# A change to a kernel

A Trainium2 kernel in raw Bass. Each change is traced through the code before it is run; then its result is given, and at the end why.

## The inputs

From the reference program:

~~~python
D_MODEL = 1024
BATCH = 1
SEQ = 512
DEPTH = 2
CTX_LEN = 256
GRID_W = 64
MIX_WIDTH = D_MODEL
GLA_HEADS = 4
GLA_DV = MIX_WIDTH // 2 // GLA_HEADS
GLA_DK = GLA_DV // 2
GLA_RANK = 16
GLA_TAU = 16.0
GLA_CHUNK = 64
GLA_K_W = GLA_HEADS * GLA_DK
GLA_V_W = GLA_HEADS * GLA_DV
FOURIER_GROUPS = 4
FOURIER_WIDTH = MIX_WIDTH // 4
CONV_GROUPS = 4
CONV_WIDTH = MIX_WIDTH - GLA_V_W - FOURIER_WIDTH
CONV_K = 3
FFN_HIDDEN = -(-8 * D_MODEL // (3 * 256)) * 256
RMS_EPS = 1e-6
N_MOD = 6
STATE_COLS = GLA_K_W + GLA_V_W + 2 * GLA_RANK
IN_COLS = STATE_COLS + GLA_K_W + GLA_V_W + FOURIER_WIDTH + 3 * CONV_WIDTH
STATE_SPLITS = [GLA_K_W, GLA_K_W + GLA_V_W, GLA_K_W + GLA_V_W + GLA_RANK]
kernel_name = "hybrid_gla_fourier_conv_dit_block"
_drawn_inputs = setup_inputs
def setup_inputs(seed: int = 0) -> dict:
    key = jax.random.key(seed)
    ks = jax.random.split(key, 24)
    f32 = jnp.float32
    D = D_MODEL
    def nrm(k, shape, scale):
        return jax.random.normal(k, shape, f32) * scale
    def gain(k, shape):
        return 1.0 + 0.05 * jax.random.normal(k, shape, f32)
    return {
        "x": nrm(ks[0], (BATCH, SEQ, D), 1.0),
        "c": nrm(ks[1], (BATCH, D), 1.0),
        "ctx": nrm(ks[2], (BATCH, CTX_LEN, D), 1.0),
        "c_ctx": nrm(ks[3], (D,), 1.0),
        "w_mod": nrm(ks[4], (DEPTH, D, N_MOD * D), 0.5 * D ** -0.5),
        "b_mod": nrm(ks[5], (DEPTH, N_MOD * D), 0.02),
        "g_mix_pre": gain(ks[6], (DEPTH, D)),
        "g_mix_post": gain(ks[7], (DEPTH, D)),
        "g_ffn_pre": gain(ks[8], (DEPTH, D)),
        "g_ffn_post": gain(ks[9], (DEPTH, D)),
        "w_in": nrm(ks[10], (DEPTH, D, IN_COLS), D ** -0.5),
        "w_dec_f": nrm(ks[11], (DEPTH, GLA_RANK, GLA_K_W), GLA_RANK ** -0.5),
        "b_dec_f": nrm(ks[12], (DEPTH, GLA_K_W), 0.1),
        "w_dec_b": nrm(ks[13], (DEPTH, GLA_RANK, GLA_K_W), GLA_RANK ** -0.5),
        "b_dec_b": nrm(ks[14], (DEPTH, GLA_K_W), 0.1),
        "gla_norm_w": gain(ks[15], (DEPTH, GLA_V_W)),
        "conv_w": nrm(ks[16], (DEPTH, CONV_K, CONV_WIDTH), CONV_K ** -0.5),
        "conv_b": nrm(ks[17], (DEPTH, CONV_WIDTH), 0.02),
        "w_out": nrm(ks[18], (DEPTH, MIX_WIDTH, D), MIX_WIDTH ** -0.5),
        "w_ffn_in": nrm(ks[19], (DEPTH, D, 2 * FFN_HIDDEN), D ** -0.5),
        "w_ffn_out": nrm(ks[20], (DEPTH, FFN_HIDDEN, D), FFN_HIDDEN ** -0.5),
    }
def setup_inputs(seed=0):
    import zlib
    import numpy as np
    out = dict(_drawn_inputs(seed))
    spreads = {}
    factors = {'ctx': 2.79,
     'c_ctx': 4.06,
     'g_mix_post': 3.214,
     'g_ffn_post': 3.18,
     'b_dec_f': 4.914,
     'b_dec_b': 4.862,
     'gla_norm_w': 5.357,
     'conv_b': 8.0}
    for name, (base, spread) in spreads.items():
        noise = np.random.default_rng([zlib.crc32(name.encode()), seed]).standard_normal(out[name].shape)
        drawn = base * np.exp(spread * noise) if base else spread * noise
        out[name] = __import__('jax').numpy.asarray(drawn.astype(out[name].dtype))
    for name, factor in factors.items():
        out[name] = (out[name] * factor).astype(out[name].dtype)
    return out
~~~

## The kernel

This version passes the check below. Parts that the changes do not touch are left out, as marked.

~~~python
import itertools
from contextlib import ExitStack
import numpy as np
import concourse.bass as bass
from concourse import mybir
from concourse.alu_op_type import AluOpType as ALU
F32 = mybir.dt.float32
F32R = mybir.dt.float32r
I32 = mybir.dt.int32
ACT = mybir.ActivationFunctionType
P = 128
DEPTH, D, SEQ, CTX = 2, 1024, 512, 256
TOK = SEQ + CTX
KT = D // P
TT_ALL, TT_LAT = TOK // P, SEQ // P
HEADS, DK, DV, RANK, CHUNK = 4, 64, 128, 16, 64
HID = 2816 // P
BLOCKS = (8, 8, 6)
EPS = 1e-6
LN_SET = "natural_log_exp_and_others"
KW, VW, FW = HEADS * DK, HEADS * DV, 256
C_LR = KW + VW
C_Q = C_LR + 2 * RANK
C_R = C_Q + KW
C_F = C_R + VW
C_B, C_C, C_U = C_F + FW, C_F + 2 * FW, C_F + 3 * FW
W_IN = ([("lr", 0, C_LR)] + [("k", j, j * P) for j in range(2)] + [("v", j, KW + j * P) for j in range(4)]
        + [("r", j, C_R + j * P) for j in range(4)] + [("q", j, C_Q + j * P) for j in range(2)]
        + [("f", j, C_F + j * P) for j in range(2)] + [("c", j, C_C + j * P) for j in range(2)]
        + [("u", j, C_U + j * P) for j in range(2)] + [("b", j, C_B + j * P) for j in range(2)])
STATE_NAMES = ("lr", "k", "v")
RAW, RING = 2, 4
STEPS = [(0, 4), (1, 5), (0, 5), (1, 4), (0, 0), (1, 3), (0, 1), (1, 2), (0, 2), (1, 1), (0, 3), (1, 0)]
GROUPS, MW = 3, 2048
DOTS = {0: dict([(x, 3) for x in range(4, 8)] + [(x, 2) for x in range(8, 18)]),
        1: dict([(x, 2) for x in range(4, 8)] + [(x, 1) for x in range(8, 16)])}
DOT_GROUPS = {0: (1, 2), 1: (1,)}
X_PIECES = 2
PB, PG, PCW, PCB, PGN, PCOLS = 0, 48, 80, 86, 88, 92
FAST = 4
HALF = TOK // 2
LOW_P, LOW_S = (0, 1, 2, 5, 6), (3, 4)
WHOLE = {0: (1, 1), 1: (1, 2), 6: (2, 2)}
READ_ACT, READ_DVE = (0, 3), (1, 2, 4, 5, 6)
def fast_pairs(b):
    first = sum(BLOCKS[:b])
    return range(max(first, FAST), first + BLOCKS[b])
def normal_pairs(L, b):
    first = sum(BLOCKS[:b])
    return range(first, min(first + BLOCKS[b], FAST) if L == 0 else first + BLOCKS[b])
def tiles_of(L):
    return (4, 5, 0, 1, 2, 3) if L == 0 else (0, 1, 2, 3)
def build_order():
    modk = lambda L, g, ks: order.extend(("modk", L, g, k) for k in ks)
    order = [("pos", 0)]
    order += [("sq", 0, 0, 0, k) for k in range(KT)] + [("rstd", 0, 0, 0)]
# ... lines 57 to 62 left out
    def tail(L, w):
        nxt = (L, 1) if w == 0 else (L + 1, 0)
        more = nxt[0] < DEPTH
        late = lambda m: order.append(("late", L, w, m))
        piece = lambda *ks: modk(1, w, () if w else ks)
        def steps(kind, s, ks):
            if kind == "res":
                order.extend(("res", L, w, s, k) for k in ks)
            elif more:
                order.extend((kind,) + nxt + (s, k) for k in ks)
        def take(m):
            order.append(("take", L, w, m))
        def ahead(m):
            if (L, w) == (0, 0) or m < RING:
                order.append(("ahead", L, w, m))
# ... lines 78 to 167 left out
    for L in range(DEPTH):
# ... lines 169 to 223 left out
ORDER = build_order()
def chunks_of(e):
    kind, L = e[0], e[1]
# ... lines 227 to 243 left out
def tokens(L, name=None):
    return TOK if L == 0 or name in STATE_NAMES else SEQ
def segments(T):
    return [(0, SEQ, 0)] + ([(SEQ, TOK, 1)] if T > SEQ else [])
def in_banks(T):
    return [(0, HALF, 0), (HALF, TOK, 512)] if T > SEQ else [(0, T, 0)]
def parts(e):
    both = e[1] == 0 or (e[0] in ("sq", "rstd", "nrm") and e[2] == 0)
    return [(0, SEQ, 0), (SEQ, TOK, 1)] if both else [(0, SEQ // 2, 0), (SEQ // 2, SEQ, 0)]
def sums_before(L, w):
    return KT * (4 * L + 2 * w)
def span(e):
    return parts(e)[e[3]]
FOUR_UNITS = ("N1", "N0", "G0", "G1")
FULL = ("z", "turn", "suffix", "dstate", "four", "gate", "score", "o", "msq", "mean")
class Plan:
    def __init__(self):
        self.n0, self.full, self.before, self.acc = {}, {}, {}, {}
# ... lines 262 to 326 left out
    def tile_turn(L, tt):
        return tiles_of(L).index(tt) % 2
PLAN = Plan()
PIECES = [e for e in ORDER if e[0] == "modk"]
PIECE = {e: i for i, e in enumerate(PIECES)}
MTURN = {e: i + 1 for i, e in enumerate(x for x in ORDER if x[0] == "mturn")}
COEF = {e: i + 1 for i, e in enumerate(x for x in ORDER if x[0] in ("mturn", "mcoef"))}
TILES = [e for e in ORDER if e[0] == "dot"]
TILE = {e: i for i, e in enumerate(TILES)}
L0_TILES = sum(DOTS[0].values())
LOW_V = (0, 3, 5, 7)
SQ, NRM, RES = ({e: i + 1 for i, e in enumerate(x for x in ORDER if x[0] == kind)} for kind in ("sq", "nrm", "res"))
YN = {e: i + 1 for i, e in enumerate(x for x in ORDER if x[:4] == ("res", 1, 1, 1) and x[4] % 2)}
IN_PSUM = (("rstd", 0, 0, 0), ("mean", 0, 0, 0), ("mean", 0, 1, 0), ("mean", 1, 0, 0), ("mean", 1, 0, 1), ("mean", 1, 1, 0), ("mean", 1, 1, 1),
           ("rstd", 0, 1, 0), ("rstd", 1, 0, 0), ("rstd", 1, 1, 0))
RSTD = {e: i + 1 for i, e in enumerate(x for x in ORDER if x[0] in ("mean", "rstd"))}
LOWS = {e: i + 1 for own in (True, False)
        for i, e in enumerate(x for x in ORDER if x[0] == "nrm" and (x[4] in LOW_V) == own)}
def before_pre(e):
    return ("res",) + ((e[1], 0) if e[2] else (e[1] - 1, 1)) + e[3:]
HALF_SEQ, HALF_CTX = SEQ // 2 + 2, CTX // 2 + 2
def width(c):
    if c[0] == "dft":
        return 2 * HALF_SEQ if c[1] < 4 else 4 * HALF_CTX
    return c[4] * P if c[0] == "fout" else 1024
X_KEPT = (64, 160)
X_BACK = {(0, 0): 32, (0, 1): 64, (1, 0): 96}
CHUNKS = [c for e in ORDER for c in chunks_of(e)]
WIDTH = [width(c) for c in CHUNKS]
N_CHUNKS = PLAN.total
TWICE = {(0, 1): PLAN.n0[("ffn_out", 0, 2)], (1, 0): PLAN.n0[("wout", 1)], (1, 1): PLAN.n0[("ffn_out", 1, 2)]}
KEPT = {n + RING + j: (L, j) for (L, _), n in TWICE.items() for j in range(4)}
FIRST_FFN = PLAN.n0[("ffn_in", 0, 0, 0)]
def replaced(n):
    return n - 2 * RING if n - RING in KEPT else n - RING
def apart(p):
    return PIECES[p][:3] == ("modk", 1, 2) and 2 <= PIECES[p][3] < 6
def piece_before(p):
    if apart(p):
        return PLAN.n0[("wout", 1)] + KT
    if PIECES[p][:3] == ("modk", 1, 2) and PIECES[p][3] >= 6:
        return PLAN.n0[("wout", 1)] + KT
    if PIECES[p][1:3] == (1, 0) and PIECES[p][3] < 2:
        return PLAN.n0[("proj", 0, 19)] + RAW + RING - 1
    if PIECES[p][1:3] == (1, 2) and PIECES[p][3] < 2:
        return PLAN.n0[("proj", 1, 17)] + RAW + RING - 1
    if PIECES[p][1:] == (1, 0, 7):
        return PLAN.n0[("late", 0, 0, 0)] + 11
    return PLAN.n0[PIECES[p - 2]] + RAW + RING - 1
def tile_before(t):
    L = TILES[t][1]
    if t - (L0_TILES if L else 0) < 2:
        return PLAN.n0[("proj", 1, 0)] + RING if L else PLAN.n0[("proj", 0, 1)] + RAW + RING - 1
    return PLAN.n0[TILES[t - 2]] + RAW + RING - 1
def bass_hybrid_block(nc: bass.Bass, stream, pairs, modw, modv, vecs, xT, pos_row, pos_col, cols, wdec, masks, mats, wide, x_keep, out):
    with ExitStack() as ctx:
        def sb(name, shape, dt=F32, stack=None):
            return (stack or ctx).enter_context(nc.sbuf_tensor(name, shape, dt))
        def sem(name):
            return ctx.enter_context(nc.semaphore(name))
        first = ExitStack()
        with first:
            raw0 = sb("raw0", [P, KT - 2, MW], stack=first)
        h_hi = sb("h_hi", [P, KT, TOK], F32R)
        h_lo = sb("h_lo", [P, KT, TOK], F32R)
        raw = sb("raw", [P, RAW, 1024])
        ring_high, ring_low, pieces_t = ExitStack(), ExitStack(), ExitStack()
        with ring_high:
            w_hi = sb("w_hi", [P, RING, 1024], F32R, stack=ring_high)
# ... lines 396 to 414 left out
        with kept_t:
            kept_m = sb("kept_m", [P, 4, 4, 256], F32R, stack=kept_t)
        mraw = sb("mraw", [P, 2, MW])
        mrow = sb("mrow", [P, 512])
        modT = sb("modT", [P, 48, 2])
# ... lines 420 to 462 left out
        with mix:
            kT = sb("kT", [P, 2, TOK], stack=mix)
            qT = sb("qT", [P, 2, TOK], stack=mix)
            ktok = sb("ktok", [P, TT_ALL, KW], stack=mix)
            vtok = sb("vtok", [P, TT_ALL, VW], stack=mix)
            ls = sb("ls", [P, TT_ALL, 2 * KW], stack=mix)
            S = sb("S", [P, 2, 12, 2, DV], stack=mix)
            r_s = sb("r_s", [P, 4, TOK], stack=mix)
            early, late = ExitStack(), ExitStack()
            with early:
                lrT = sb("lrT", [97, TOK], stack=early)
                eu = sb("eu", [P, 2, KW], stack=early)
                vst = sb("vst", [P, 2, TOK], stack=early)
                zs = sb("zs", [P, 2, 2 * KW], stack=early)
                cgz = sb("cgz", [P, 2, TOK], stack=early)
                bg = sb("bg", [P, 2, TOK], stack=early)
            uF = vst
            fy = ktok[:, :, :].rearrange("p (c a) b -> p c (a b)", c=2)
            cv = zs[:, :, :].rearrange("p a b -> p (a b)")[:, 0:TOK]
            with late:
                E = sb("E", [P, 2, 3, 2, 2, P], stack=late)
                Pm = sb("Pm", [P, 2, 2, 2, 2, P], stack=late)
                osq = sb("osq", [P, 4 * P], stack=late)
                rb = sb("rb", [P, 2, 4, P], stack=late)
        def ps(name, n):
            return ctx.enter_context(nc.psum_tensor(name, [P, n], F32))
        A = [ps("A0", 1024), ps("A1", 1024)]
        N = ps("N", 1024)
        G = [ps("G0", 512), ps("G1", 512)]
        first_in = [sem(f"first_in{j}") for j in range(KT - 2)]
        apart_in = [sem(f"apart_in{j}") for j in range(4)]
        mod_in, mod_used = [sem(f"mod_in{j}") for j in range(2)], sem("mod_used")
        vec_in, vec_silu = sem("vec_in"), sem("vec_silu")
        tile_in, tile_used = [sem(f"tile_in{j}") for j in range(2)], sem("tile_used")
        raw_in = [sem(f"raw_in{j}") for j in range(RAW)]
        hi_done, lo_done, chunk_used = sem("hi_done"), sem("lo_done"), sem("chunk_used")
        free = {u: sem(f"free_{u}") for u in ("A0", "A1", "N0", "N1", "G0", "G1")}
        full = {k: sem(f"full_{k}") for k in FULL}
        one_in, ident_in = sem("one_in"), sem("ident_in")
        par_in, consts_in, x_in, ctx_in, wd_in = (
            sem("par_in"), sem("consts_in"), sem("x_in"), sem("ctx_in"), sem("wd_in"))
        x_kept, x_back, out_sent = sem("x_kept"), sem("x_back"), sem("out_sent")
        eps_set = sem("eps_set")
        csil_zero, csil_ready = sem("csil_zero"), sem("csil_ready")
        lr_ones = sem("lr_ones")
        zneg_ready, zln_ready, ku_ready = sem("zneg_ready"), sem("zln_ready"), sem("ku_ready")
        ab_hi, four_f, four_hi, four_lo = sem("ab_hi"), sem("four_f"), sem("four_hi"), sem("four_lo")
        conv_f, conv_hi, conv_ready = sem("conv_f"), sem("conv_hi"), sem("conv_ready")
        qk_ready, r_scaled = sem("qk_ready"), sem("r_scaled")
# ... lines 512 to 526 left out
        def col(L, at, n=1):
            return par[:, L * PCOLS + at:L * PCOLS + at + n]
        def turn(L, tt):
            return tiles_of(L).index(tt) % 2
        def nth(L, tt):
            return 6 * L + tiles_of(L).index(tt)
        def chunk_at(n):
            if n in KEPT:
                own, j = KEPT[n]
                if own == 0 and j >= 2:
                    return [kept_m[:, 2 * (j - 2) + i, 0:WIDTH[n] // 256, :] for i in range(2)]
                hi, lo = (h_hi, h_lo) if j < 2 else (y_ctx, x_ctx)
                return [t[:, 4 * (j % 2):4 * (j % 2) + WIDTH[n] // 256, SEQ:TOK] for t in (hi, lo)]
            return w_hi[:, n % RING, 0:WIDTH[n]], w_lo[:, n % RING, 0:WIDTH[n]]
        def like_chunk(n, t):
            return t.rearrange("p (a b) -> p a b", b=256) if n in KEPT else t
        def out_banks(j, T):
            return A[j][:, :].rearrange("p (b t) -> p b t", b=2)[:, :, 0:HALF] if T > SEQ else A[j][:, 0:T]
        def by_bank(t, T):
            return t.rearrange("p (b t) -> p b t", b=2) if T > SEQ else t
        def k_tile(n, k):
            if n in KEPT:
                return [t[:, k // 2, k % 2 * P:k % 2 * P + P] for t in chunk_at(n)]
            return [t[:, k * P:(k + 1) * P] for t in chunk_at(n)]
        def lo_wait(eng, n):
            eng.wait_ge(lo_done, n + 1)
        def read_out(eng, e):
            for u, before in PLAN.before[e]:
                eng.wait_ge(free[u], before + 1)
        def proj(L, name, j):
            return ("proj", L, [w[:2] for w in W_IN].index((name, j)))
        def h_wait(eng, L, w, s, k):
            e = ("nrm", L, w, s, k)
            eng.wait_ge(hlo_ready_v if k in LOW_V else hlo_ready_p, LOWS[e])
        def unit_of(e):
            u = PLAN.before[e][0][0]
            return G[int(u[1])][:, :] if u[0] == "G" else N[:, 512 * int(u[1]):512 * int(u[1]) + 512]
        def sum_bank(e):
            at = PLAN.before[e if e[0] == "mean" else ("sq",) + e[1:4] + (0,)][0][0]
            t0, t1, _ = span(e)
            return {"N0": N[:, 0:t1 - t0], "N1": N[:, 512:512 + t1 - t0], "G0": G[0][:, 0:t1 - t0],
                    "G1": G[1][:, 0:t1 - t0]}[at]
        def rstd_at(e):
            t0, t1, _ = span(e)
            return sum_bank(e) if e in IN_PSUM else rstd[:, t0:t1]
        def sq_at(e):
            s, k = e[3:]
            at = 256 * (1 + k // 2 % 2)
            return sqs[k % 2][:, at:at + CTX] if s else sqs[k % 2][:, 0:span(e)[1]]
        def scaled(e, j):
            t0, t1, _ = span(e)
            return ((N, G[1]) if e[3] else A)[j % 2][:, 0:t1 - t0]
        affine = {k: (N[:, 0:SEQ], A[1][:, 0:SEQ])[i % 2] for i, k in enumerate(LOW_V)}
        def affine_at(e):
            t0, t1, _ = span(e)
            return affine[e[4]][:, 0:t1 - t0] if ("rstd",) + e[1:4] in IN_PSUM and e[4] in LOW_V else y[:, e[4], t0:t1]
        def tile_at(t):
            return mraw[:, 0, 1024 * (t % 2):1024 * (t % 2) + 1024]
        def vec_at(v):
            return mraw[:, 1, 1024 * v:1024 * v + 1024]
        def piece_at(p):
            if apart(p):
                return piece_apart[PIECES[p][3] - 2]
            return raw0[:, p - 2, :] if 2 <= p < KT else mraw[:, p % 2, :]
        def piece_in(p):
            if apart(p):
                return apart_in[PIECES[p][3] - 2], 16
            if 2 <= p < KT:
                return first_in[p - 2], 16
            return mod_in[p % 2], 16 * (1 + sum(1 for q in range(p % 2, p, 2) if not apart(q) and not 2 <= q < KT))
        def o_at(b, h):
            pr, hp = divmod(h, 2)
            return A[b][:, hp * 512 + pr * P:hp * 512 + (pr + 1) * P]
        def o_all(b, mean):
            return A[b][:, :].rearrange("p (q m r) -> p q m r", q=2, m=2)[:, :, mean, :]
        def halves_of(L, ch):
            for t0, n, at in ((0, SEQ, 0), (SEQ, CTX, HALF_SEQ))[:1 if L else 2]:
                yield fy[:, ch, t0:t0 + n // 2 + 1], A[ch][:, at:at + n // 2 + 1]
                yield fy[:, ch, t0 + n - 1:t0 + n // 2:-1], A[ch][:, 512 + at + 1:512 + at + n // 2]
        def chunk_kind(n):
            return CHUNKS[n][0]
        def y_all(h, tt):
            return h[:, 0:4, tt * P:(tt + 1) * P].rearrange("p (r q) t -> p q r t", q=2)
        def quarter(t):
            return t.rearrange("p (k t) -> p k t", k=4)
        ring_f = lambda q, pos: f_weight(w_sum, q, pos)
        x_flat = x[:, :, :].rearrange("p a b -> p (a b)")
        m_flat = mraw[:, :, :].rearrange("p a b -> p (a b)")
        H4 = 4 * HALF
        T_hi, T_lo = {1: t1_hi, 2: t2_hi, 3: t3_hi, 4: t4_hi}, {1: t1_lo, 2: t2_lo, 3: t3_lo, 4: t4_lo}
        T_f = {1: quarter(t1_f[:, :, :].rearrange("p a b -> p (a b)")), 2: quarter(x_flat[:, H4:2 * H4]),
               3: quarter(x_flat[:, 3 * H4:4 * H4]), 4: quarter(m_flat[:, H4:2 * H4])}
        def y_block(k2, t2):
            return y[:, 4 * k2:4 * k2 + 4, HALF * t2:HALF * t2 + HALF]
        def h_block(k2, t2):
            return [t[:, 4 * k2:4 * k2 + 4, HALF * t2:HALF * t2 + HALF] for t in (h_hi, h_lo)]
        def t_block(j):
            return [t[j] for t in (T_hi, T_lo)]
        def n_out(b):
            return PLAN.n0[("ffn_out", 0, b)]
        def ring_half(q, pos):
            b = block_of(q)
            h = (2 * (n_out(b) % RING) + pos) % (2 * RING)
            return h // 2, slice(h % 2 * 512, h % 2 * 512 + 512)
        def f_weight(t, q, pos):
            s, cols = ring_half(q, pos)
            return t[:, s, cols]
        def A_raw(q, i, j):
            if q % 2 == 0:
                return raw[:, i - 1, 512 * (j - 1):512 * j]
            if i == 1:
                return m_flat[:, 2 * H4 + 512 * (j - 1):2 * H4 + 512 * j]
            return f_weight((w_place, w_sum)[j - 1], q, 7)
        BANKS = [N[:, 0:HALF], N[:, 512:512 + HALF], G[0][:, 0:HALF], G[1][:, 0:HALF],
                 A[0][:, 0:HALF], A[0][:, 512:512 + HALF], A[1][:, 0:HALF], A[1][:, 512:512 + HALF]]
        BANK_UNIT = ("N0", "N1", "G0", "G1", "A0", "A0", "A1", "A1")
        def block_of(q):
            return next(b for b in range(len(BLOCKS)) if q + FAST in fast_pairs(b))
        def in_block(q, pos):
            return 7 * (q + FAST - fast_pairs(block_of(q))[0]) + pos
        def bank(q, pos):
            return BANKS[in_block(q, pos) % 8]
        def readers(b, units):
            last = fast_pairs(b)[-1] - FAST
            uses = [(q, pos) for q in (last - 1, last) for pos in range(7)][-8:]
            uses = [u for u in uses if BANK_UNIT[in_block(*u) % 8] in units]
            return max([got(*u) for u in uses if u[1] in READ_ACT], default=0), max([summed(*u) for u in uses if u[1] in READ_DVE], default=0)
        def got(q, pos):
            return 2 * q + READ_ACT.index(pos) + 1
        def summed(q, pos):
            return 5 * q + READ_DVE.index(pos) + 1
# ... lines 658 to 661 left out
        def _(sp):
            sp.dma_start(par[:, :], cols).then_inc(par_in, 16)
            sp.dma_start(one_d[:, :], wide[:, 256:384]).then_inc(one_in, 16)
            def piece(p):
                if apart(p):
                    sp.wait_ge(ylo_ready, 6 + len(tiles_of(1)))
                elif p >= KT:
                    sp.wait_ge(tile_used, L0_TILES if PIECES[p][2] == 0 else len(TILES))
                    sp.wait_ge(mod_used, max(q for q in range(p) if q % 2 == p % 2 and not apart(q) and not 2 <= q < KT) + 1)
                sp.dma_start(piece_at(p), modw[p]).then_inc(piece_in(p)[0], 16)
# ... lines 672 to 679 left out
            def pair_read(q):
                sp.wait_ge(f_lo, 5 * (q + 1))
                sp.wait_ge(sums_ready, 4 * (q + 1))
            def pair(q):
                if q > 1:
                    pair_read(q - 2)
                if q % 2 == 0:
                    for j in range(2):
                        sp.dma_start(raw[:, j, :], pairs[q, :, j, :]).then_inc(pair_in[0], 16)
                else:
                    if q == 1:
                        sp.wait_ge(mod_used, PIECE[("modk", 1, 0, KT - 1)] + 1)
                    sp.dma_start(m_flat[:, 2 * H4:2 * H4 + 1024], pairs[q, :, 0, :]).then_inc(pair_in[1], 16)
                    for j in (1, 2):
                        sp.dma_start(A_raw(q, 2, j), pairs[q, :, 1, 512 * (j - 1):512 * j]).then_inc(pair_in[1], 16)
            def tile(t):
                if t in (0, L0_TILES):
                    if t:
                        sp.wait_ge(chunk_used, TWICE[0, 1] + KT)
                    sp.wait_ge(mod_used, PIECE[("modk", 1 if t else 0, 0, KT - 1)] + 1)
                    nv = 1 if t else 2
                    sp.dma_start(mraw[:, 1, 0:1024 * nv], vecs[:, 0:1024 * nv].to_broadcast([P, 1024 * nv])).then_inc(vec_in, 16)
                if t > 1:
                    sp.wait_ge(tile_used, t - 1)
                sp.dma_start(tile_at(t), modv[t]).then_inc(tile_in[t % 2], 16)
            p, t = KT, 0
            for n in range(N_CHUNKS):
                while t < len(TILES) and tile_before(t) <= n:
                    tile(t)
                    t += 1
                while p < len(PIECES) and piece_before(p) <= n:
                    piece(p)
                    p += 1
                for b in range(len(BLOCKS)):
                    if n == n_out(b):
                        sp.wait_ge(lo_done, n)
                        for m in fast_pairs(b):
                            if m == fast_pairs(b)[1]:
                                sp.wait_ge(chunk_used, n)
                            pair(m - FAST)
                        pair_read(fast_pairs(b)[-2] - FAST)
                if n == FIRST_FFN + RING + 1:
                    sp.wait_ge(xnew_ready, KT + RES[("res", 0, 0, 1, KT - 1)])
                    for s in range(0, KT, 4):
                        sp.dma_start(x_keep[:, s:s + 4, :], x[:, s:s + 4, :]).then_inc(x_kept, 16)
                if n == RAW:
                    sp.wait_ge(xnew_ready, KT)
                    sp.wait_ge(ctx_in, 16)
                    for k in range(0, KT, 2):
                        sp.dma_start(x_keep[:, k:k + 2, :], x[:, k:k + 2, :]).then_inc(x_kept, 16)
                if n >= RAW:
                    sp.wait_ge(lo_done, n - RAW + 1)
                sp.dma_start(raw[:, n % RAW, 0:WIDTH[n]], stream[n, :, 0:WIDTH[n]]).then_inc(raw_in[n % RAW], 16)
                if n == RING - 1:
                    sp.dma_start(wd[:, :], wdec[:, 0, :]).then_inc(wd_in, 16)
# ... lines 735 to 737 left out
        def _(pool):
            done = [0]
            pool.wait_ge(coef_step, 1)
            def low(n, i=None):
                at = n + 1
                pool.wait_ge(hi_done, at if i is None else 4 * i + at)
                hi, lo = chunk_at(n)
                pool.tensor_tensor(lo, like_chunk(n, raw[:, n % RAW, 0:WIDTH[n]]), hi.bitcast(F32),
                                   ALU.subtract).then_inc(lo_done, 1)
# ... lines 747 to 759 left out
            for e in ORDER:
                if e[0] == "res" and e in YN:
                    low_until(N_CHUNKS)
                    k, (t0, t1, _) = e[4], span(e)
                    pool.wait_ge(rstd_copied, 1)
                    pool.tensor_tensor(y[:, k, t0:t1], y[:, k, t0:t1], rstd[:, t0:t1], ALU.mult).then_inc(yn_ready, 1)
                if e[0] == "fold":
                    low_until(PLAN.n0[("wout", e[1])])
                    T = tokens(e[1])
# ... lines 769 to 791 left out
        def _(pe):
            def unit_free(e):
                for u, before in PLAN.before[e]:
                    if before:
                        pe.wait_ge(free[u], before)
            def split_matmul(dst, n, ranges, k, src, first, last):
                (wh, wl), (hi, lo) = k_tile(n, k), src
                for a, b, p in ((wh, hi, 0), (wh, lo, 1), (wl, hi, 2)):
                    for t0, t1, at in ranges:
                        m = pe.matmul(dst[:, at:at + t1 - t0], a, b[:, k, t0:t1], start=(first and p == 0),
                                      stop=(last and p == 2))
                return m
            def project(dst, n, ranges, src, K=KT, ready=None, first=0):
                for i in range(K):
                    k = (first + i) % K
                    if ready:
                        ready(k)
                    m = split_matmul(dst, n, ranges, k, src, i == 0, i == K - 1)
                return m
            def modulate(e):
                _, L, g, k = e
                p, dst = PIECE[e], G[0]
                unit_free(e)
                if p == 0:
                    pe.wait_ge(csil_ready, 1)
                pe.wait_ge(*piece_in(p))
                for j in range(4):
                    mm = pe.matmul(dst[32 * j:32 * j + 32, 0:512], csil[:, k, :], piece_at(p)[:, 512 * j:512 * j + 512],
                                   start=(k == 0), stop=(k == KT - 1))
                mm.then_inc(mod_used, 1)
            def own_part(e, s):
                t0, t1, _ = parts(e)[s]
                return [(t0, t1, t0)]
            H = (h_hi, h_lo)
            for e in ORDER:
# ... lines 827 to 844 left out
                elif kind == "head":
# ... lines 846 to 857 left out
                    if e == ("head", 0, 0, 1, 0):
                        pe.wait_ge(h_whole, len(LOW_V))
                    m = project(dst, n, own_part(("nrm",) + pre, s), H, ready=lambda k: h_wait(pe, *pre, s, k))
                    if s == len(parts(("nrm",) + pre)) - 1:
                        m.then_inc(chunk_used, 1)
# ... lines 863 to 994 left out
                    def ready(k):
                        if k == 0:
                            pe.wait_ge(ylo_ready, 6 * L + len(tiles_of(L)))
# ... lines 998 to 1010 left out
                    def ffn_chunk(j, i=None):
                        pe.wait_ge(lo_done, (0 if i is None else 4 * i) + (n0 + j + 1))
                        pe.wait_ge(free[f"A{j % 2}"], (0 if i is None else 2 * i) + (PLAN.acc[e][j % 2] + j // 2))
                        project(A[j % 2], n0 + j, in_banks(tokens(L)), H).then_inc(chunk_used, 1)
# ... lines 1015 to 1055 left out
                    def ready(k):
                        if k == BLOCKS[e[2]] - 1:
                            pe.wait_ge(g_ready, last)
                    def out_chunk(j, i=None):
                        pe.wait_ge(lo_done, (0 if i is None else 4 * i) + (n0 + j + 1))
                        pe.wait_ge(free[f"A{j % 2}"], (0 if i is None else 2 * i) + (PLAN.acc[e][j % 2] + j // 2))
                        if L == 0 and j < 2:
                            taken, added = readers(e[2], ("A0",) if j == 0 else BANK_UNIT)
                            pe.wait_ge(f_got, taken)
                            pe.wait_ge(f_sum, added)
                        project(A[j % 2], n0 + j, ranges, (g_hi, g_lo), K=BLOCKS[e[2]],
                                ready=ready).then_inc(half_done if e[2] == 2 else chunk_used, 1)
# ... lines 1068 to 1093 left out
        def _(act):
            steps = [0]
            def link(ins):
                steps[0] += 1
                ins.then_inc(act_step, 1)
                act.wait_ge(act_step, steps[0])
            def high(n, i=None, per=4, width=None):
                if n >= N_CHUNKS:
                    return
                r = 16 * (n // RAW + 1)
                act.wait_ge(raw_in[n % RAW], r if i is None else (16 * per // RAW) * i + r)
                width = width or (WIDTH[n] if i is None else 1024)
                src = raw[:, n % RAW, 0:width]
# ... lines 1107 to 1134 left out
            def fast_hi(q, pos):
                if pos in WHOLE:
                    act.wait_ge(pair_in[q % 2], (32, 48)[q % 2] * (q // 2 + 1))
                else:
                    act.wait_ge(sums_ready, 4 * q + {3: 2, 2: 2, 4: 3, 5: 4}[pos])
                src = A_raw(q, *WHOLE[pos]) if pos in WHOLE else ring_f(q, pos)
                act.activation(f_weight(w_hi, q, pos), src, ACT.Copy).then_inc(f_hi, 1)
            def first_hi(b, step):
                act.wait_ge(chunk_used, n_out(b) - 3 + step)
                for pos in ((0, 1), (2, 3), (4, 5), (6,))[step]:
                    fast_hi(fast_pairs(b)[0] - FAST, pos)
# ... lines 1146 to 1192 left out
            for e in ORDER:
# ... lines 1194 to 1205 left out
                elif kind == "proj":
                    name, j, _ = W_IN[e[2]]
                    T = tokens(L, name)
# ... lines 1209 to 1214 left out
                    if L == 0 and (name, j) == ("b", 0):
                        act.wait_ge(tile_used, L0_TILES)
                    if name == "u":
                        high(n0 + RING)
# ... lines 1219 to 1242 left out
                elif kind == "z":
# ... lines 1244 to 1246 left out
                    link(act.activation(zs[:, b, :], zs[:, b, :], ACT.Exp))
                    act.activation(zs[:, b, :], zs[:, b, :], ACT.Ln, bias=1.0).then_inc(zln_ready, 1)
                    if L == 0 and e[2] % 2:
                        high(n0 - 1 + RING)
# ... lines 1251 to 1268 left out
                elif kind == "dft":
                    if chunk_kind(n0 + RING) == "dft":
                        high(n0 + RING)
                    if e[2] == 0:
                        for j in range(2):
                            act.wait_ge(conv_f, 2 * L + j + 1)
                            act.activation(h_hi[:, 6 + j, 0:tokens(L)], bg[:, j, 0:tokens(L)], ACT.Copy).then_inc(conv_hi, 1)
                    if e[2] == (3 if L else 4):
                        act.wait_ge(chunk_used, n0 + 1)
# ... lines 1278 to 1318 left out
                elif kind == "wout":
                    if L == 0:
                        act.wait_ge(full["z"], PLAN.full[("z", 0, TT_ALL - 1)])
                        act.dma_start(wd[:, :], wdec[:, 1, :]).then_inc(wd_in, 16)
                    for j in range(2, 4) if L else ():
# ... lines 1324 to 1371 left out
                    def gate_pair(q, i=None):
                        c, at = n0 + 2 * q, 0 if i is None else i
                        high(c + RING, i)
                        act.wait_ge(chunk_used, 4 * at + (c + 1))
                        act.wait_ge(g_ready, 2 * at + (p0 + q + 1))
                        own = 512 * q if i is None else 0
                        act.activation(sil[:, 0:T], A[0][:, own:own + T], ACT.Silu).then_inc(free["A0"], 1)
                        high(c + 1 + RING, i)
                        act.wait_ge(free["A1"], 2 * at + (PLAN.acc[e][1] + q + 1))
                        g = slice(q, q + 1) if i is None else bass.ds(2 * i + q, 1)
                        act.activation(g_hi[:, g, 0:T], sqb[:, 0:1, 0:T], ACT.Copy).then_inc(ghi_ready, 1)
# ... lines 1383 to 1460 left out
        def _(dve):
            steps = [0]
            def link(ins):
                steps[0] += 1
                ins.then_inc(dve_step, 1)
                dve.wait_ge(dve_step, steps[0])
            marks = itertools.count()
            def marked(done):
                m = next(marks)
                dve.memset(mark[:, m:m + 1], 0.0).then_inc(done, 1)
# ... lines 1471 to 1473 left out
            def gather(L, g):
                a, b = 16 * g, 16 * g + 16
                src = G[0][:, 0:512].rearrange("p (m r) -> p m r", r=32)
                for v in range(2):
                    m = dve.tensor_tensor(modT[:, a:b, v], src[:, :, v], col(L, PB + a, b - a), ALU.add)
                return m
            def coefficients(L, a, b):
                for w in range(a // KT, b // KT):
                    src = modT[:, w * KT:(w + 1) * KT, :]
                    for v in range(1 if L and w > 1 else 2):
                        if w % 3 == 0:
                            m = dve.tensor_copy(coef[:, L, w, :, v], src[:, :, v])
                        else:
                            gain = col(L, PG + KT * {1: 0, 2: 1, 4: 2, 5: 3}[w], KT)
                            m = dve.scalar_tensor_tensor(coef[:, L, w, :, v], src[:, :, v], 1.0 if w % 3 == 1 else 0.0,
                                                         gain, ALU.add, ALU.mult)
                m.then_inc(coef_step, 1)
# ... lines 1491 to 1504 left out
            def sum_low(q, pos):
                lo = f_weight(w_lo, q, pos)
                dve.wait_ge(f_hi, 7 * q + pos + 1)
                dve.wait_ge(sums_ready, 4 * q + 3)
                dve.tensor_tensor(lo, ring_f(q, pos), f_weight(w_hi, q, pos).bitcast(F32), ALU.subtract).then_inc(f_lo_v, 1)
            def first_sums(b, step):
                q = fast_pairs(b)[0] - FAST
                dve.wait_ge(chunk_used, n_out(b) - 2 + step)
                for pos in ((3, 2), (4, 5))[step]:
                    weight_sum(q, pos)
                if step:
                    sum_low(q, 3)
                    sum_low(q, 4)
            def t_sums(j):
                a, b = {1: (y_block(0, 1), y_block(0, 0)), 3: (y_block(1, 1), y_block(0, 1)),
                        2: (y_block(1, 1), T_f[1]), 4: (y_block(1, 0), T_f[2])}[j]
                dve.tensor_tensor(T_f[j], a, b, ALU.subtract).then_inc(t_sum, 1)
            def t_lows(j):
                dve.wait_ge(t_sum, 4)
                dve.wait_ge(t_hi, {1: 1, 3: 2, 2: 3, 4: 4}[j])
                dve.tensor_tensor(T_lo[j][:, :, :], T_f[j], T_hi[j][:, :, :].bitcast(F32), ALU.subtract).then_inc(t_lo, 1)
            def fast_pair(b, q, last):
                gp = q + FAST - sum(BLOCKS[:b])
                at = 7 * q
                step = lambda ins, n: (ins.then_inc(f_step, 1), dve.wait_ge(f_step, 2 * q + n))
                if q == 0:
                    dve.wait_ge(chunk_used, n_out(b))
# ... lines 1532 to 1563 left out
                dve.wait_ge(f_sum, summed(q, 6))
                dve.tensor_tensor(sil[:, 0:TOK], sil[:, 0:TOK], up, ALU.mult).then_inc(f_gated, 1)
                dve.wait_ge(ghi_ready, q + FAST + 1)
                dve.tensor_tensor(g_lo[:, gp:gp + 1, :], sqb[:, 0:1, :], g_hi[:, gp:gp + 1, :].bitcast(F32),
                                  ALU.subtract).then_inc(g_ready, 1)
            for e in ORDER:
                kind, L = e[0], e[1]
                n0 = PLAN.n0[e]
                if kind == "pos":
                    dve.wait_ge(x_in, 48)
                    for k in range(KT):
                        p = posr[:, k, :].rearrange("p (r c) -> p r c", c=1).to_broadcast([P, 8, 64]) if k < 4 else \
                            posc[:, k - 4:k - 3, :].to_broadcast([P, 8, 64])
                        xk = x[:, k, 0:SEQ].rearrange("p (r c) -> p r c", r=8)
                        dve.tensor_tensor(xk, xk, p, ALU.add).then_inc(xnew_ready, 1)
                elif kind == "mturn":
                    g = e[2]
                    dve.wait_ge(mod_turned, MTURN[e])
                    gather(L, g).then_inc(free["G0"], 1)
                    dve.wait_ge(free["G0"], PLAN.before[("modk", L, g, 0)][0][1] + 1)
                    coefficients(L, 16 * g, 16 * g + 16)
                    dve.wait_ge(coef_step, COEF[e])
                elif kind == "dot":
                    t, m = TILE[e], e[2]
                    if t in (0, L0_TILES):
                        dve.wait_ge(vec_silu, L + 1)
                    dve.wait_ge(tile_in[t % 2], 16 * (t // 2 + 1))
                    if L == 0:
                        if t:
                            dve.wait_ge(tile_used, t)
                        unused = bg[:, :, :].rearrange("p a b -> p (a b)")[:, 0:1024]
                        dve.scalar_tensor_tensor(unused, tile_at(t), 1.0, vec_at(0), ALU.mult, ALU.mult,
                                                 accum_out=modT[:, m, 0:1])
                    dve.scalar_tensor_tensor(tile_at(t), tile_at(t), 1.0, vec_at(1 - L), ALU.mult, ALU.mult,
                                             accum_out=modT[:, m, 1 - L:2 - L]).then_inc(tile_used, 1)
                elif kind == "mcoef":
                    a, b = 16 * e[2], 16 * e[2] + 16
                    dve.wait_ge(tile_used, TILE[("dot", L, b - 1)] + 1)
                    for v in range(2 - L):
                        bias = dve.tensor_tensor(modT[:, a:b, v], modT[:, a:b, v], col(L, PB + a, b - a), ALU.add)
                    link(bias)
                    coefficients(L, a, b)
                    dve.wait_ge(coef_step, COEF[e])
                elif kind == "proj":
                    name, j, _ = W_IN[e[2]]
                    T = tokens(L, name)
                    if e[2] == 0:
# ... lines 1611 to 1615 left out
                    if name == "r":
                        read_out(dve, e)
                        dve.tensor_scalar(r_s[:, j, 0:T], r_s[:, j, 0:T], col(L, PGN + j), None, ALU.mult).then_inc(r_scaled, 1)
                    if name == "u":
                        read_out(dve, proj(L, "c", j))
                        dve.wait_ge(chunk_used, n0 + 1)
                        cu = by_bank(cgz[:, j, 0:T], T)
                        m = dve.tensor_tensor(cu, cu, out_banks(PLAN.acc[e], T), ALU.mult)
                        m.then_inc(free[f"A{PLAN.acc[e]}"], 1)
                    if name == "b":
                        read_out(dve, proj(L, "u", j))
                        for t0, t1, _ in segments(T):
                            tap = [col(L, PCW + 2 * w + j) for w in range(3)]
                            link(dve.tensor_scalar(cv[:, t0:t1], cgz[:, j, t0:t1], tap[1], col(L, PCB + j), ALU.mult, ALU.add))
                            link(dve.scalar_tensor_tensor(cv[:, t0 + 1:t1], cgz[:, j, t0:t1 - 1], tap[0], cv[:, t0 + 1:t1],
                                                          ALU.mult, ALU.add))
                            link(dve.scalar_tensor_tensor(cv[:, t0:t1 - 1], cgz[:, j, t0 + 1:t1], tap[2], cv[:, t0:t1 - 1],
                                                          ALU.mult, ALU.add))
                        read_out(dve, proj(L, "b", j))
                        dve.tensor_tensor(bg[:, j, 0:T], bg[:, j, 0:T], cv[:, 0:T], ALU.mult).then_inc(conv_f, 1)
                elif kind == "z":
                    tt = e[2]
                    b, q = tt % 2, TT_ALL * L + tt
                    dve.wait_ge(full["z"], PLAN.full[e])
                    link(dve.tensor_scalar(zs[:, b, :], unit_of(e), -1.0, None, ALU.mult))
                    dve.tensor_tensor(zs[:, b, :], zs[:, b, :], unit_of(e), ALU.min).then_inc(zneg_ready, 1)
                    dve.wait_ge(zln_ready, q + 1)
                    m = dve.scalar_tensor_tensor(ls[:, tt, :], unit_of(e), 0.0, zs[:, b, :], ALU.min, ALU.subtract)
                    m.then_inc(free[PLAN.before[e][0][0]], 1)
                elif kind == "suffix":
# ... lines 1646 to 1648 left out
                    read_out(dve, e)
                    dve.tensor_tensor(eu[:, g, :], eu[:, g, :], ktok[:, tt, :], ALU.mult).then_inc(ku_ready, 1)
                elif kind == "dstate":
                    g, tt = STEPS[e[2]]
# ... lines 1653 to 1676 left out
                elif kind == "dft":
                    T = tokens(L)
# ... lines 1679 to 1701 left out
                elif kind == "gate":
# ... lines 1703 to 1712 left out
                    dve.tensor_tensor(eq, eq, many(qT, 4), ALU.mult)
                    dve.tensor_tensor(E[:, b, 2, :, :, :], E[:, b, 2, :, :, :], many(kT, 2), ALU.mult).then_inc(qk_ready, 1)
                elif kind == "score":
                    b = turn(L, e[2])
# ... lines 1717 to 1723 left out
                elif kind == "msq":
# ... lines 1725 to 1732 left out
                    heads = rb[:, b, :, :].rearrange("p (q r) t -> p q r t", q=2)
                    dve.tensor_tensor(heads, heads, y_all(r_s, tt), ALU.mult).then_inc(yg_ready, 1)
                    dve.wait_ge(yhi_ready, q + 1)
                    dve.tensor_tensor(y_all(h_lo, tt), rb[:, b, :, :].rearrange("p (q r) t -> p q r t", q=2),
# ... lines 1737 to 1746 left out
                elif kind in ("wout", "ffn_out"):
# ... lines 1748 to 1755 left out
                    def evict(j, i=None):
                        ym = y[:, j:j + 1, t0:t1] if i is None else y[:, bass.ds(4 * i + j, 1), t0:t1]
                        src = A[j % 2][:, t0:t1].rearrange("p (a t) -> p a t", a=1)
                        if last and (L or kind == "ffn_out"):
                            dve.wait_ge(half_done, KT * list(TWICE).index((L, int(kind == "ffn_out"))) + j + 1)
                        else:
                            dve.wait_ge(chunk_used, (0 if i is None else 4 * i) + (n0 + j + 1))
                        return ym, src, dve.tensor_tensor(ym, src, ym, ALU.add) if add else dve.tensor_copy(ym, src)
# ... lines 1764 to 1767 left out
                    else:
                        square = N[:, 512:512 + t1 - t0].rearrange("p (a t) -> p a t", a=1)
                        total = sqb[:, 1:2, t0:t1]
                        for j in range(KT):
# ... lines 1772 to 1776 left out
                            else:
                                link(m)
                                dve.tensor_tensor(square, src, ym, ALU.mult).then_inc(free[f"A{j % 2}"], 1)
                                dve.wait_ge(free[f"A{j % 2}"], PLAN.acc[e][j % 2] + j // 2 + 1)
                            dve.tensor_tensor(total, square, total, ALU.add).then_inc(ssq_ready, 1)
                            dve.wait_ge(ssq_ready, sums + j + 1)
                elif kind == "take":
# ... lines 1784 to 1790 left out
                    if m == KT - 1:
                        out = dve.tensor_tensor(ym, src, ym, ALU.add) if w else dve.tensor_copy(ym, src)
                        out.then_inc(free[f"A{m % 2}"], 1)
                        read_out(dve, late)
                        dve.tensor_tensor(sil[:, t0:t1], ym, ym, ALU.mult).then_inc(ssq_ready, 1)
                        continue
                    if w:
# ... lines 1798 to 1800 left out
                    else:
                        link(dve.tensor_copy(ym, src))
                        dve.tensor_tensor(square, src, ym, ALU.mult).then_inc(free[f"A{m % 2}"], 1)
                        read_out(dve, late)
                    dve.wait_ge(ssq_ready, sums_before(L, w) + KT + m)
                    dve.tensor_tensor(ssq[:, t0:t1], square, ssq[:, t0:t1], ALU.add).then_inc(ssq_ready, 1)
                elif kind == "ffn_in" and L == 0:
                    for q in range(FAST):
# ... lines 1809 to 1812 left out
                        gate, u_out = (by_bank(sil[:, 0:TOK], TOK), out_banks(1, TOK)) if q else (sil[:, 0:TOK], A[1][:, 0:TOK])
                        dve.tensor_tensor(gate, gate, u_out, ALU.mult).then_inc(free["A1"], 1)
                        if q == 2:
                            first_sums(0, 0)
# ... lines 1817 to 1838 left out
                elif kind == "ffn_in":
                    T, nb = tokens(L), BLOCKS[e[2]]
                    p0 = HID * L + e[3]
                    def gate_pair(q, i=None):
                        at = 0 if i is None else i
                        dve.wait_ge(free["A0"], 2 * at + (PLAN.acc[e][0] + q + 1))
                        dve.wait_ge(chunk_used, 4 * at + (n0 + 2 * q + 2))
                        own = 512 * q if i is None else 0
                        dve.tensor_tensor(sil[:, 0:T], sil[:, 0:T], A[1][:, own:own + T], ALU.mult).then_inc(free["A1"], 1)
                        dve.wait_ge(ghi_ready, 2 * at + (p0 + q + 1))
                        gp = slice(q, q + 1) if i is None else bass.ds(2 * i + q, 1)
                        dve.tensor_tensor(g_lo[:, gp, 0:T], sqb[:, 0:1, 0:T], g_hi[:, gp, 0:T].bitcast(F32),
                                          ALU.subtract).then_inc(g_ready, 1)
# ... lines 1852 to 1879 left out
                elif kind == "nrm":
# ... lines 1881 to 1887 left out
                    dve.scalar_tensor_tensor(affine_at(e), x[:, k, t0:t1], coef[:, L, 3 * w + 1, k, v:v + 1],
                                             rstd_at(at), ALU.mult, ALU.mult).then_inc(haff_ready, 1)
                    for j in ((k - 1, k) if k == KT - 1 else (k - 1,)):
                        if j in LOW_V:
# ... lines 1892 to 1911 left out
    def tile(w, k0, K, m):
        return w[k0 * P:(k0 + K) * P, m:m + P].reshape(K, P, -1).transpose(1, 0, 2)
# ... lines 1914 to 1930 left out
def pair_layout(a):
    out = np.zeros((HID - FAST, P, 2, KT, P), np.float32)
    for q, p in enumerate(range(FAST, HID)):
        for j in range(2):
            m = (p + j * HID) * P
            out[q, :, j] = a["w_ffn_in"][0][:, m:m + P].reshape(KT, P, P).transpose(1, 0, 2)
    return out.reshape(HID - FAST, P, 2, KT * P)
def mod_layout(a):
    out = np.zeros((len(PIECES), P, 4, 4, P), np.float32)
    for (_, L, g, k), dst in zip(PIECES, out):
        w = a["w_mod"][L][k * P:(k + 1) * P, MW * g:MW * (g + 1)].reshape(P, 4, 4, P)
        dst[...] = w.transpose(0, 2, 1, 3)
    return out.reshape(len(PIECES), P, MW)
def dot_layout(a):
    return np.stack([a["w_mod"][L][:, m * P:(m + 1) * P].T for _, L, m in TILES])
def constants():
# ... lines 1947 to 1950 left out
    before, after = same & (s_ <= t_), same & (s_ >= t_)
# ... lines 1952 to 1963 left out
    row, c = np.repeat(np.arange(rows, dtype=np.float32), 64), np.tile(np.arange(64, dtype=np.float32), rows)
# ... lines 1965 to 1969 left out
def feature_major(a):
    return np.ascontiguousarray(a.T.reshape(-1, P, a.shape[0]).transpose(1, 0, 2))
def kernel(**inputs):
# ... lines 1973 to 1980 left out
    for L in range(DEPTH):
# ... lines 1982 to 1985 left out
    for L in range(DEPTH):
# ... lines 1987 to 2006 left out
    args = [nc.dram_tensor(k, v.shape, _mybir.dt.from_np(v.dtype), kind="ExternalInput").ap() for k, v in arrays.items()]
    args.append(nc.dram_tensor("x_keep", (P, KT, TOK), F32, kind="Internal").ap())
    args.append(nc.dram_tensor("out_0_dram", (P, KT, SEQ), F32, kind="ExternalOutput").ap())
# ... lines 2010 to 2014 left out
~~~

## The check

Each version is built for the chip and then run in the instruction-level simulator with its race detector on. The run must end, and the outputs must be finite and agree with the reference within bounds. A version can fail by a data race, a semaphore race, a deadlock, NaN or inf, wrong values, a read of memory that it has not written, or a refusal by the build. The simulator fills memory that was never written with NaN and refuses most reads of bytes that still belong to an earlier tile. The race detector takes semaphore waits and drains, with what follows from them, as order. Queue order serves between TensorE's matmuls and transposes, except in the row-tile case below; on another engine it does not order a compute instruction's write after an earlier compute instruction's read, whatever the distance. It also counts as data races, when nothing orders them, two engines on one PSUM bank and 32-partition quadrant, reads included; two matmuls from different row tiles of one tiling mode into one bank and quadrant; and two Pool instructions in which different Q7 cores both read or both write the same 16 partitions, the cores being counted from each operand's start partition. A wait on an engine's compute instruction covers its earlier compute instructions. Most reads of SBUF or PSUM bytes last written under another tensor's name are refused, padding included.

## Change 1, to the kernel above

~~~diff
--- before.py
+++ after.py
@@ -32,8 +32,9 @@
 RAW, RING = 2, 4
 STEPS = [(0, 4), (1, 5), (0, 5), (1, 4), (0, 0), (1, 3), (0, 1), (1, 2), (0, 2), (1, 1), (0, 3), (1, 0)]
 GROUPS, MW = 3, 2048
-DOTS = {0: dict([(x, 3) for x in range(4, 8)] + [(x, 2) for x in range(8, 18)]),
+DOTS = {0: dict([(x, 3) for x in range(4, 6)] + [(x, 2) for x in range(6, 19)]),
         1: dict([(x, 2) for x in range(4, 8)] + [(x, 1) for x in range(8, 16)])}
+SLOTS = 3
 DOT_GROUPS = {0: (1, 2), 1: (1,)}
 X_PIECES = 2
 PB, PG, PCW, PCB, PGN, PCOLS = 0, 48, 80, 86, 88, 92
@@ -375,9 +376,9 @@
     return PLAN.n0[PIECES[p - 2]] + RAW + RING - 1
 def tile_before(t):
     L = TILES[t][1]
-    if t - (L0_TILES if L else 0) < 2:
+    if t - (L0_TILES if L else 0) < SLOTS:
         return PLAN.n0[("proj", 1, 0)] + RING if L else PLAN.n0[("proj", 0, 1)] + RAW + RING - 1
-    return PLAN.n0[TILES[t - 2]] + RAW + RING - 1
+    return PLAN.n0[TILES[t - SLOTS]] + RAW + RING
 def bass_hybrid_block(nc: bass.Bass, stream, pairs, modw, modv, vecs, xT, pos_row, pos_col, cols, wdec, masks, mats, wide, x_keep, out):
     with ExitStack() as ctx:
         def sb(name, shape, dt=F32, stack=None):
@@ -493,7 +494,7 @@
         apart_in = [sem(f"apart_in{j}") for j in range(4)]
         mod_in, mod_used = [sem(f"mod_in{j}") for j in range(2)], sem("mod_used")
         vec_in, vec_silu = sem("vec_in"), sem("vec_silu")
-        tile_in, tile_used = [sem(f"tile_in{j}") for j in range(2)], sem("tile_used")
+        tile_in, tile_used = [sem(f"tile_in{j}") for j in range(SLOTS)], sem("tile_used")
         raw_in = [sem(f"raw_in{j}") for j in range(RAW)]
         hi_done, lo_done, chunk_used = sem("hi_done"), sem("lo_done"), sem("chunk_used")
         free = {u: sem(f"free_{u}") for u in ("A0", "A1", "N0", "N1", "G0", "G1")}
@@ -581,7 +582,9 @@
             t0, t1, _ = span(e)
             return affine[e[4]][:, 0:t1 - t0] if ("rstd",) + e[1:4] in IN_PSUM and e[4] in LOW_V else y[:, e[4], t0:t1]
         def tile_at(t):
-            return mraw[:, 0, 1024 * (t % 2):1024 * (t % 2) + 1024]
+            if t % SLOTS < 2:
+                return mraw[:, 0, 1024 * (t % SLOTS):1024 * (t % SLOTS) + 1024]
+            return bg[:, :, :].rearrange("p a b -> p (a b)")[:, 0:1024] if t < L0_TILES else mraw[:, 1, 1024:2048]
         def vec_at(v):
             return mraw[:, 1, 1024 * v:1024 * v + 1024]
         def piece_at(p):
@@ -699,9 +702,9 @@
                     sp.wait_ge(mod_used, PIECE[("modk", 1 if t else 0, 0, KT - 1)] + 1)
                     nv = 1 if t else 2
                     sp.dma_start(mraw[:, 1, 0:1024 * nv], vecs[:, 0:1024 * nv].to_broadcast([P, 1024 * nv])).then_inc(vec_in, 16)
-                if t > 1:
-                    sp.wait_ge(tile_used, t - 1)
-                sp.dma_start(tile_at(t), modv[t]).then_inc(tile_in[t % 2], 16)
+                if t >= SLOTS:
+                    sp.wait_ge(tile_used, t - SLOTS + 1)
+                sp.dma_start(tile_at(t), modv[t]).then_inc(tile_in[t % SLOTS], 16)
             p, t = KT, 0
             for n in range(N_CHUNKS):
                 while t < len(TILES) and tile_before(t) <= n:
@@ -1587,11 +1590,13 @@
                     t, m = TILE[e], e[2]
                     if t in (0, L0_TILES):
                         dve.wait_ge(vec_silu, L + 1)
-                    dve.wait_ge(tile_in[t % 2], 16 * (t // 2 + 1))
+                    if t == 0:
+                        read_out(dve, ("z", 0, TT_ALL - 1))
+                    dve.wait_ge(tile_in[t % SLOTS], 16 * (t // SLOTS + 1))
                     if L == 0:
                         if t:
                             dve.wait_ge(tile_used, t)
-                        unused = bg[:, :, :].rearrange("p a b -> p (a b)")[:, 0:1024]
+                        unused = zs[:, :, :].rearrange("p a b -> p (a b)")
                         dve.scalar_tensor_tensor(unused, tile_at(t), 1.0, vec_at(0), ALU.mult, ALU.mult,
                                                  accum_out=modT[:, m, 0:1])
                     dve.scalar_tensor_tensor(tile_at(t), tile_at(t), 1.0, vec_at(1 - L), ALU.mult, ALU.mult,
~~~

### Trace

1. Hunks in order.
 - `DOTS[0]`: three dots after projections 4 and 5, two after 6 to 18. `SLOTS = 3` is new.
 - `tile_before`: the first three tiles of a layer go early; later ones at `n0[TILES[t - SLOTS]] + RAW + RING`.
 - `tile_in`: three semaphores.
 - `tile_at`: slot 2 is `bg` in layer 0 and `mraw[:, 1, 1024:2048]` in layer 1.
 - SP `tile`: waits `tile_used >= t - SLOTS + 1`, increments `tile_in[t % SLOTS]`.
 - DVE `dot`: a `read_out` of the last z at t = 0, new modulus, and `unused` moves from `bg` to `zs`.

2. Tile counts. Old layer 0: 4·3 + 10·2 = 32. New: 2·3 + 13·2 = 32. `DOT_GROUPS[0]` has two groups of 16 columns, also 32, so `L0_TILES` stays 32. Layer 1 stays 4·2 + 8 = 16, total 48. New placement: x=4 takes 0-2, x=5 takes 3-5, x=6 takes 6-7, x=16 takes 26-27, x=17 takes 28-29, x=18 takes 30-31.

3. Semaphore values. Tiles 2, 5, ..., 29 are ten increments of `tile_in[2]`, reaching 160. Tile 32 is slot 2 (32 % 3 = 2), and its wait is 16·(32//3 + 1) = 176, the eleventh. Tile 33 in slot 0 follows 0, 3, ..., 30 (eleven) and waits for 192. Tile 47 is slot 2: 16·16 = 256, the sixteenth. Could two DMAs share a count in flight? Tile t is issued only after `tile_used >= t - 2`, which means dot t-3 finished, and that dot had waited on its own full 16. Each value has one meaning.

4. Slot reuse. Tile 3 waits `tile_used >= 1`, tile 16 waits for 14, tile 47 for 45: each is the old owner of the slot. `tile_used` is attached to the second `scalar_tensor_tensor`, the in-place write, and a wait on it covers the first one's read too.

5. Layer 0 slot 2, `bg`. Tile 2 is written by DMA under the name `bg` and read by the dot under the same name: 2·768 = 1536 columns, of which 1024 are taken. Does something own the bytes earlier? The DMA comes at `n0[("proj",0,1)] + 5`, after n == RAW, where SP waits `xnew_ready >= KT`, and after `mod_used` for the eight layer 0 pieces. `raw0` holds 6·2048·4 = 49152 bytes, exactly what `h_hi` and `h_lo` take after it, so it does not reach `bg`. The allocations at 420 to 462 are left out. The old DVE writes of the discarded product to `bg` are gone, so while it is a slot only DMA and in-place writes remain there.

6. The end of `bg` as a slot. ACT's evacuation for ("b", 0) has `act.wait_ge(tile_used, L0_TILES)`, which now covers tile 29 in `bg` as well. Dots after x=18 still precede projection 19, so ACT is not waiting for a dot behind it.

7. `zs` as the unused output. It is [P, 2, 512], flattened to 1024 columns of fp32 in SBUF: a legal shape. Could it be overwritten while z is live? `read_out(dve, ("z", 0, TT_ALL - 1))` waits for the `free` increment attached to DVE's last read of `zs`; ACT's `Ln` write came before through `zln_ready`. Successive dots wait `tile_used >= t`, which orders the writes to `zs`. The opposite danger is that the z event lies after dot 0 in ORDER: DVE would wait on its own later instruction. The three deferred calls `high(n0 - 1 + RING)` at odd z fit z pairs around projections 1 to 3, but the lines that place them are left out.

8. `cv` is a view of `zs`, first written at ("b", 0). Is dot 31's discarded write finished? `read_out(dve, proj(L, "u", 0))` is met before dot 31 and does not cover it. The wait that would is in `mcoef` of group 2: `dve.wait_ge(tile_used, TILE[("dot", L, b - 1)] + 1)` = 32. If that event follows the last dot directly, the `cv` write is ordered. Its position in ORDER is left out, so this is the weak point. Reading `cv` itself is safe, as `link` follows each write.

9. Deadlock on SP, layer 0. Let b be the first projection's chunk, one chunk per projection. Tile 3 is issued at n = b+5+6 = b+11. Passing iteration b+10 needs `lo_done >= b+9`, the low part of chunk b+8, whose high part ACT makes at projection 4 once chunk b+4 is used. That precedes dot 0, and SP needs nothing behind dot 3. Last: tile 31 comes from tile 28, n = b+18+6 = b+24. The low part needed is chunk b+21, from projection 17, where `high(n0 + RING)` stands under `name == "u"`.

10. Piece (1,0,0) is placed at `n0[("proj",0,19)] + 5` = b+24 and waits `tile_used >= 32`. Does SP block there with tile 31 unsent? The tile loop runs before the piece loop in the same iteration, and b+24 <= b+24 holds, so tile 31 is sent first; tile 30 went at b+23. Dot 31 needs chunk b+18, long loaded. The bound is exact, yet met.

11. Layer 1 slot 2, `mraw[:, 1, 1024:2048]`. The vec DMA there has nv = 1 and covers 0:1024; the dot reads `vec_at(0)`. So the upper half is not a vector any more. Earlier owners include odd pieces, covered by `mod_used` through (1,0,7), and `m_flat[:, 3072:4096]`, the raw half of an odd fast pair. The last such pair is q = 17. SP waits `chunk_used >= TWICE[0, 1] + KT` before tile 32, at the end of the layer 0 FFN, whose products required those splits. The details inside `fast_pair` are left out. ACT's layer 1 SiLU width is also left out; it must match nv.

12. Layer 1 pacing. Tiles 32, 33, 34 wait for 30, 31, 32, all reached. Tile 35 is at the layer's base + 11 and waits for 33; dot 32 lies after projection 4, and the chunk +8 needed comes from that projection. Tile 47 follows dot 44 (x=12): +19, before piece (1,2,0) at +22, which waits for 48. No cycle.

13. Weighing. Counts, slots, semaphore values and the exact SP bound all hold. No certain fault is found. The riskiest new access is the shared use of `zs`: on entry it is closed by the `read_out` at t = 0, and on exit it rests on the `tile_used >= 32` wait of `mcoef`, whose place is not printed. A race there is the main alternative, a deadlock from a late z event the second. The forecast is a pass.

Verdict before the run: it passes the check (chance of passing: 73 in 100).

### Result

The version passed the check. It also gave the right result on a Trainium2 chip.

## Why change 1 passed

A near version was refused by the build:

~~~text
AssertionError: TensorScalarPtr output 0 (N): the access pattern [[1024, 128], [0, 2], [1, 512]] ([step, count] pairs, steps in elements) names some elements more than once. No semaphore wait can go between two writes of one instruction, and bass does not define which of them stays (an accumulating DMA loses additions). Name each element once, or split the instruction into several, each waiting for the one before to complete.
  line 2014, in kernel: bass_hybrid_block(nc, *args)
  line 1463, in bass_hybrid_block: @block.vector
  line 1599, in _: dve.scalar_tensor_tensor(unused, halves(tile_at(t)), 1.0, halves(vec_at(0)), ALU.mult, ALU.mult,
~~~

From that version to this one:

~~~diff
--- before.py
+++ after.py
@@ -1591,11 +1591,12 @@
                     if t in (0, L0_TILES):
                         dve.wait_ge(vec_silu, L + 1)
+                    if t == 0:
+                        read_out(dve, ("z", 0, TT_ALL - 1))
                     dve.wait_ge(tile_in[t % SLOTS], 16 * (t // SLOTS + 1))
                     if L == 0:
                         if t:
                             dve.wait_ge(tile_used, t)
-                        halves = lambda a: a.rearrange("p (a b) -> p a b", a=2)
-                        unused = N[:, 0:512].rearrange("p (a b) -> p a b", a=1).to_broadcast([P, 2, 512])
-                        dve.scalar_tensor_tensor(unused, halves(tile_at(t)), 1.0, halves(vec_at(0)), ALU.mult, ALU.mult,
+                        unused = zs[:, :, :].rearrange("p a b -> p (a b)")
+                        dve.scalar_tensor_tensor(unused, tile_at(t), 1.0, vec_at(0), ALU.mult, ALU.mult,
                                                  accum_out=modT[:, m, 0:1])
                     dve.scalar_tensor_tensor(tile_at(t), tile_at(t), 1.0, vec_at(1 - L), ALU.mult, ALU.mult,
~~~

The easiest place to break is where the discarded product of each layer 0 dot goes, because `bg` is now tile slot 2. The output must name each element once and must not hit live data. `unused = zs[:, :, :].rearrange("p a b -> p (a b)")` names 2·512 = 1024 distinct columns for 1024 inputs.

The near version used `N[:, 0:512]` with `to_broadcast([P, 2, 512])`. That is the message's `[[1024, 128], [0, 2], [1, 512]]`, in which step 0 with count 2 names 512 columns twice. The build refused it. The rule comes from the message; the DMA page of the Trainium skill states a like rule for DMA destinations only.

Moving to `zs` adds a hazard with the z stage. `read_out(dve, ("z", 0, TT_ALL - 1))` closes it: it waits for the `free` increment on the last `scalar_tensor_tensor` that reads `zs`. `dve.wait_ge(tile_used, t)` orders successive discarded writes. The version without that `read_out` but with `zs` was not run.

The slots hold as well: the tile that reuses a slot waits `tile_used >= t - SLOTS + 1`, and each of the three `tile_in` semaphores has one DMA in flight.

The trace in hindsight. The forecast was right. Step 7 decided it, with steps 3 and 4 for the slots: 160, 176, 192 and 256 recount correctly, and tiles 3, 16 and 47 wait for 1, 14 and 45. Steps 9 and 10 recount too: tile 31 and piece (1,0,0) both fall at b+24, tile first. Step 7 called the shape legal without testing that each output element is named once, which is what refused the near version. Steps 5, 7, 8 and 11 rested on left-out lines, and the z placement in step 7 was a guess. The pass settles that dot 0 does not wait on a later z, that `cv` writes are ordered after dot 31, likely by the `mcoef` wait, and that the pacing does not deadlock.

To carry over. When a discarded output moves to other scratch, check that its access pattern names every element once, with no step-0 dimension, and that a wait covers the scratch's last earlier reader. When slots are added, recount the reuse wait, the semaphore index and the issue point together.
